# A change to a kernel

A Trainium2 kernel in Tile for eight cores. Each change is traced through the code before it is run; then its result is given, and at the end why.

## The inputs

From the reference program:

~~~python
D_MODEL = 2048
BATCH = 1
SEQ = 256
DEPTH = 2
GRID_W = 64
CTX_LEN = 256
N_MIXERS = 2
MIXER_MLA = 0
MIXER_FOURIER = 1
N_MLA_LAYERS = (DEPTH + 1) // 2
N_FNO_LAYERS = DEPTH // 2
N_HEADS = 16
Q_LORA = 512
KV_LORA = 512
QK_NOPE = 128
QK_ROPE = 64
V_DIM = 128
ROPE_BASE = 10000.0
Q_BLOCK = 128
SM_SCALE = (QK_NOPE + QK_ROPE) ** -0.5
FNO_GROUPS = 8
FNO_GROUP_DIM = D_MODEL // FNO_GROUPS
D_FF = 5632
CONV_W = 3
NORM_EPS = 1e-6
N_MOD = 6
kernel_name = "hybrid_mla_fnet_convffn_dit"
_drawn_inputs = setup_float32
def setup_float32(seed: int = 0) -> dict:
    key = jax.random.key(0)
    ks = jax.random.split(key, 20)
    nrm = jax.random.normal
    f32 = jnp.float32
    D = D_MODEL
    return {
        "x": nrm(ks[0], (BATCH, SEQ, D), f32),
        "c": nrm(ks[1], (BATCH, D), f32),
        "ctx": nrm(ks[2], (BATCH, CTX_LEN, D), f32),
        "c_ctx": nrm(ks[3], (D,), f32),
        "ada_w": nrm(ks[4], (DEPTH, D, N_MOD * D), f32) * D ** -0.5,
        "ada_b": nrm(ks[5], (DEPTH, N_MOD * D), f32) * 0.02,
        "norm1_g": 1.0 + 0.02 * nrm(ks[6], (DEPTH, D), f32),
        "norm2_g": 1.0 + 0.02 * nrm(ks[7], (DEPTH, D), f32),
        "mla_w_dqkv": nrm(ks[8], (N_MLA_LAYERS, D, Q_LORA + KV_LORA + QK_ROPE), f32) * D ** -0.5,
        "mla_q_norm_g": 1.0 + 0.02 * nrm(ks[9], (N_MLA_LAYERS, Q_LORA), f32),
        "mla_kv_norm_g": 1.0 + 0.02 * nrm(ks[10], (N_MLA_LAYERS, KV_LORA), f32),
        "mla_w_uq": nrm(ks[11], (N_MLA_LAYERS, Q_LORA, N_HEADS * (QK_NOPE + QK_ROPE)), f32) * Q_LORA ** -0.5,
        "mla_w_ukv": nrm(ks[12], (N_MLA_LAYERS, KV_LORA, N_HEADS * (QK_NOPE + V_DIM)), f32) * KV_LORA ** -0.5,
        "mla_w_o": nrm(ks[13], (N_MLA_LAYERS, N_HEADS * V_DIM, D), f32) * (N_HEADS * V_DIM) ** -0.5,
        "fno_w": nrm(ks[14], (N_FNO_LAYERS, D, D), f32) * D ** -0.5,
        "ffn_w_up": nrm(ks[15], (DEPTH, D, 2 * D_FF), f32) * D ** -0.5,
        "ffn_conv_w": nrm(ks[16], (DEPTH, CONV_W, 2 * D_FF), f32) * CONV_W ** -0.5,
        "ffn_conv_b": nrm(ks[17], (DEPTH, 2 * D_FF), f32) * 0.02,
        "ffn_w_down": nrm(ks[18], (DEPTH, D_FF, D), f32) * D_FF ** -0.5,
        "final_norm_g": 1.0 + 0.02 * nrm(ks[19], (D,), f32),
    }
def setup_float32(seed=0):
    import zlib
    import numpy as np
    out = dict(_drawn_inputs(seed))
    spreads = {}
    factors = {'norm1_g': 6.941,
     'norm2_g': 2.841,
     'mla_q_norm_g': 8.0,
     'mla_kv_norm_g': 8.0,
     'ffn_conv_b': 3.589,
     'final_norm_g': 2.922}
    for name, (base, spread) in spreads.items():
        noise = np.random.default_rng([zlib.crc32(name.encode()), seed]).standard_normal(out[name].shape)
        drawn = base * np.exp(spread * noise) if base else spread * noise
        out[name] = __import__('jax').numpy.asarray(drawn.astype(out[name].dtype))
    for name, factor in factors.items():
        out[name] = (out[name] * factor).astype(out[name].dtype)
    return out
def setup_inputs():
    return {k: jnp.asarray(v).astype(jnp.bfloat16) for k, v in setup_float32(0).items()}
~~~

## The kernel

This version passes the check below. Parts that the changes do not touch are left out, as marked.

~~~python
import numpy as np
import ml_dtypes
import concourse.bass as bass
import concourse.tile as tile
from concourse import mybir
BF = mybir.dt.bfloat16
F32 = mybir.dt.float32
F16 = mybir.dt.float16
ALU = mybir.AluOpType
ACTF = mybir.ActivationFunctionType
AX = mybir.AxisListType
DEP = mybir.DependencyInfo(mybir.DependencyClass.Sync, mybir.DependencyReason.DATA)
G8 = [list(range(8))]
A8 = ("core_a", "core_b", "hbm")
D = 2048
EPS = 1e-6
DFF = 5632
FF = DFF // 8
SM = 192 ** -0.5
CAP = 1100000
def input_shard_spec():
    return {
# ... lines 23 to 34 left out
def _tables():
# ... lines 36 to 54 left out
    C, S = np.cos(th) / 16.0, np.sin(th) / 16.0
# ... lines 56 to 60 left out
class _K:
    def __init__(self, tc, ins, outs):
        self.tc, self.nc, self.ins, self.outs = tc, tc.nc, ins, outs
        self.loads = []
        self.q = []
        self.pending = None
        self.ncoll = 0
    def load(self, out, in_):
        self.q.append((out, in_))
    def mark(self, name):
        self.q.append(name)
    def gate(self, ins, name):
        self.pending = ins
        self.pump(name)
    def pump(self, name):
        while True:
            e = self.q.pop(0)
            if isinstance(e, str):
                assert e == name, (e, name)
                return
            i = self.issue(*e)
            if self.pending is not None:
                self.tc.add_manual_dep(i.ins, self.pending.ins.name, DEP, reason="gate")
                self.pending = None
    def issue(self, out, in_):
# ... lines 86 to 89 left out
        tot = n
        for prev, m in reversed(self.loads):
            tot += m
            if tot > CAP:
                self.tc.add_manual_dep(i.ins, prev.ins.name, DEP, reason="window")
# ... lines 95 to 97 left out
    def coll(self, outs, sems):
        self.ncoll += 1
        return self.tc.collective(replica_groups=G8, shared_outs=outs, sems=sems)
    def run(self):
        tc, nc, ins = self.tc, self.nc, self.ins
        early_np, trig_np, late_np, sel_np = _tables()
        early_d = nc.inline_tensor(early_np, name="early_tab")
        trig_d = nc.inline_tensor(trig_np, name="trig_tab")
        late_d = nc.inline_tensor(late_np, name="late_tab")
        self.sel_d = nc.inline_tensor(sel_np, name="sel_tab")
        import contextlib
        with contextlib.ExitStack() as st:
            P = lambda name, bufs=1: st.enter_context(tc.sbuf_pool(name=name, bufs=bufs))
            self.cp = P("const")
            self.wp = P("weights")
            self.tp = P("work", 2)
            self.psp = st.enter_context(tc.psum_pool(name="ps", bufs=6))
            self.psm = st.enter_context(tc.psum_pool(name="psm", bufs=1))
            ET = mybir.EngineType
            with tc.manual_schedule(engines={ET.PE, ET.Activation, ET.DVE, ET.Pool, ET.SP}):
                self.body(early_d, trig_d, late_d)
    def mm(self, shape=(128, 512), dt=F32):
        return self.psp.tile(list(shape), dt, name="mm", tag="mm")
    def sm(self, shape, dt=F32):
        return self.psm.tile(list(shape), dt, name="smt", tag="smt", bufs=2)
    def warm(self, n):
        ps = self.sm([128, 256])
        for _ in range(int(2 * n)):
            self.nc.tensor.matmul(ps[:], self.fill[:, 0:128], self.fill[:], start=True, stop=True)
    def body(self, early_d, trig_d, late_d):
        tc, nc, ins = self.tc, self.nc, self.ins
        cp, wp, tp = self.cp, self.wp, self.tp
        V, A, T, PL = nc.vector, nc.scalar, nc.tensor, nc.gpsimd
        T_ = lambda shape, dt, name, tag=None: cp.tile(list(shape), dt, name=name, tag=tag or name)
# ... lines 132 to 140 left out
        PL.dma_start(out=rc_[0:16, :], in_=ins["c"].rearrange("o (k p) -> (o k) p", p=128))
        PL.dma_start(out=rc_[16:32, :], in_=ins["c_ctx"].rearrange("(k p) -> k p", p=128))
        A.dma_start(out=early[:], in_=early_d[:, :])
        rows = T_([28, 128], BF, "rows")
        rowsB = T_([14, 128], BF, "rowsB")
        PL.dma_start(out=rows[0:4, :], in_=ins["norm1_g"].rearrange("l (t p) -> (l t) p", p=128))
# ... lines 147 to 155 left out
        pls = [wp.tile([128, 8, 192 + 64 * i], F16, name=f"pl{i}", tag=f"dnw{i}", bufs=1) for i in range(2)]
        rc1 = [wp.tile([128, 8, 192 + 64 * i], F16, name=f"rc1{i}", tag="dnw2" if i else "late", bufs=1) for i in range(2)]
        G = {}
        ada = {}
        def load_ada(l, m, halves=None, brk=None, at=2):
            if halves:
                hs_ = [wp.tile([128, 8, 256], BF, name="adah", tag=t, bufs=1) for t in halves]
                sl = lambda k: (hs_[k // 8], k % 8)
            else:
                w = wp.tile([128, 16, 256], BF, name="adaw", tag="adaw", bufs=3)
                sl = lambda k: (w, k)
            src = ins["ada_w"][l, :, m * 2048 : (m + 1) * 2048][:, bass.ds(pid * 256, 256)]
            src = src.rearrange("(k p) n -> p k n", p=128)
            for q in range(4):
                t, o = sl(q * 4)
                if q == at and brk:
                    self.mark(brk)
                self.load(t[:, o : o + 4, :], src[:, q * 4 : q * 4 + 4, :])
            ada[l, m] = lambda k, c: sl(k)[0][:, sl(k)[1], c * 128 : (c + 1) * 128]
        load_ada(0, 1)
        wdq = wp.tile([128, 2, 1152], BF, name="wdq", tag="wdq", bufs=1)
# ... lines 177 to 180 left out
        wuq = wp.tile([128, 4, 512], BF, name="wuq")
        usrc = ins["mla_w_uq"].rearrange("o (t p) n -> p (o t) n", p=128)
        self.load(wuq[:, :, 0:384], usrc)
        wukv = wp.tile([128, 4, 512], BF, name="wukv", tag="wukv", bufs=1)
# ... lines 185 to 194 left out
        def load_col(w, src):
            for q in range(4):
                self.load(w[:, q * 4 : q * 4 + 4, :], src[:, q * 4 : q * 4 + 4, :])
        load_ada(0, 2)
        wo = wp.tile([128, 16, 256], BF, name="wo", tag="wo", bufs=1)
        wsrc = ins["mla_w_o"].rearrange("o (t p) n -> p (o t) n", p=128)
        load_ada(0, 4, brk='c')
# ... lines 202 to 204 left out
        dnt = wp.tile([128, 2048], BF, name="dnt")
        def load_up(l, g, marks={}):
            c0, n, vo = ((0, 256, 256), (256, 448, 512))[g]
            w = wp.tile([128, 16, vo + n], BF, name=f"up{g}", tag=f"up{g}", bufs=1)
            wv = w[:].rearrange("p (r t) n -> p t r n", t=2)
            m = (4, 2)[g]
            i = 0
            for t in range(2):
                for r0 in range(0, 8, m):
                    for h in range(2):
                        if i in marks:
                            self.mark(marks[i])
                        i += 1
                        src = ins["ffn_w_up"][l][:, h * DFF : (h + 1) * DFF][:, bass.ds(pid * FF + c0, n)]
                        src = src.rearrange("(r t p) n -> p t r n", t=2, p=128)[:, t, r0 : r0 + m, :]
                        self.load(wv[:, t, r0 : r0 + m, h * vo : h * vo + n], src)
            up[l, g] = w
        def load_dn(l):
            src = ins["ffn_w_down"][l]
            ws = []
            for jj in range(3):
                w = wp.tile([128, 2 if jj < 2 else 1, 2048], BF, name="dnw", tag=f"dnw{jj}", bufs=1)
                for q in range(2 if jj < 2 else 1):
                    j = jj * 2 + q
                    for c in range(2):
                        cs_ = slice(c * 1024, (c + 1) * 1024)
                        self.load(w[:, q, cs_], src[j * 128 : (j + 1) * 128, cs_])
                    ws.append(w[:, q, :])
            self.load(dnt[0:64, :], src[640:704, :])
            ws.append(dnt[:])
            dn[l] = ws
        ones = T_([128, 128], BF, "ones")
        V.memset(ones[:], 1.0)
        mhalf = T_([128, 4], F32, "mhalf")
# ... lines 239 to 266 left out
        n1g = lambda l: vec[:, 2 * l : 2 + 2 * l]
# ... lines 268 to 272 left out
        mods = {}
        gps = {}
        def gemv_mm(l, m, both=False):
            w = ada[l, m]
            n = 2 if both else 1
            ps = self.sm([128, 2, 2])
            for t in range(2):
                for k in range(16):
                    T.matmul(ps[:, t, 0:n], w(k, t), cs[:, k, 0:n],
                             start=k == 0, stop=k == 15)
            gps[l, m] = ps
        def gemv_add(l, m, both=False, out=None):
            ps = gps[l, m]
            o = out if out is not None else T_([128, 2, 2], F32, f"mod{l}{m}")
            b = adabv[:, l, m, :]
            if both:
                V.tensor_tensor(o[:], ps[:], b.unsqueeze(2).broadcast_to([128, 2, 2]), ALU.add)
            else:
                V.tensor_tensor(o[:, :, 0], ps[:, :, 0], b, ALU.add)
            mods[l, m] = o
            return o
        def gemv(l, m, both=False, out=None):
            gemv_mm(l, m, both)
            return gemv_add(l, m, both, out)
        def gvec(l, m, g, name, both=False, k=float(D) ** 0.5):
            o = mods[l, m]
            r = T_([128, 2, 2], F32, name)
            gs = T_([128, 2], F32, name + "s")
            V.tensor_scalar(gs[:], g, k, None, ALU.mult)
            for t in range(2):
                n = 2 if both else 1
                V.tensor_scalar(r[:, t, 0:n], o[:, t, 0:n], 1.0, gs[:, t : t + 1], ALU.add, ALU.mult)
            return r
# ... lines 306 to 324 left out
        gemv_add(0, 1, both=True)
# ... lines 326 to 332 left out
        with self.coll([r[:] for r in rc1] + [bpr[:]], 3) as cc:
            def wkv(t, c0):
                return wdq[:, t, c0 : c0 + 128]
            def dq(i, k):
                ev = A.copy if i else V.tensor_copy
                pl = pls[i]
                if k == 0:
                    ps = self.mm([128, 2, 256])
                    for j2 in range(2):
                        j = 2 * i + j2
                        for t in range(2):
                            T.matmul(ps[:, j2, :], wdq[:, t, j * 128 : (j + 1) * 128], hs[:, t, 256:512],
                                     start=t == 0, stop=t == 1)
                    ev(pl[:, :, 0:192].rearrange("p r (j f) -> p r j f", j=2)[:, :, :, 0:32],
                       ps[:].rearrange("p j (r i) -> p r j i", r=8))
                else:
                    ps = self.mm()
                    c0 = 512 + (2 * i + k - 1) * 128
                    for t in range(2):
                        T.matmul(ps[:], wkv(t, c0), hs[:, t, :], start=t == 0, stop=t == 1)
                    dst = pl[:, :, (k - 1) * 96 + 32 : k * 96] if k < 3 else pl[:, :, 192:256]
                    return ev(dst.rearrange("p r (g i) -> p r g i", g=2), v_kv(ps[:]))
            sstot = T_([128, 4], F32, "sstot")
# ... lines 356 to 358 left out
            V.tensor_scalar(r1l[:], sstot[:], 1.0 / D, EPS, ALU.mult, ALU.add)
            PL.tensor_copy(wdq[:, :, 1088:1152], wdq[:, :, 1024:1088])
            PL.tensor_tensor(r1t[:], r1l[:], mhalf[:], ALU.pow)
            incs = []
            for k in range(4):
                for i in ((1, 0) if k < 3 else (1,)):
                    last = dq(i, k)
                if k == 1:
# ... lines 367 to 378 left out
            def send1(i):
                incs.append(cc.remote_dma_broadcast_einops(rc1[i][:], pls[i][:], remote_sem=cc.sems[i],
                                                           rearrange="R p S f -> S p R f"))
            send1(0)
            xT = T_([128, 2, 256], BF, "xT")
            V.tensor_copy(xT[:], xps_[0][:])
            gemv_mm(0, 0, both=True)
            self.warm(5)
            shr = T_([128, 2, 2], F16, "shr")
            for v in range(2):
                V.tensor_tensor(shr[:, :, 1 - v], gps[0, 0][:, :, v], adabv[:, 0, 0, :], ALU.add)
            psB = self.sm([128, 14])
            for j in range(4):
                for t in range(2):
                    T.matmul(psB[:, 3 * j : 3 * j + 1], wdq[:, t, j * 128 : (j + 1) * 128], shr[:, t, 1:2],
                             start=t == 0, stop=t == 1)
            for j in range(5):
                c0 = 512 + j * 128
                o = 3 * j + 1 if j < 4 else 12
                for t in range(2):
                    T.matmul(psB[:, o : o + 2], wkv(t, c0), shr[:, t, :], start=t == 0, stop=t == 1)
            self.warm(1.5)
            bp = T_([128, 14], F16, "bp")
            last = V.tensor_copy(bp[:], psB[:])
            self.gate(last, 'c')
            incb = cc.remote_dma_broadcast_einops(bpr[:], bp[:], remote_sem=cc.sems[2], repeat="R p f -> S p R f")
            send1(1)
# ... lines 406 to 415 left out
            V.tensor_copy(epsr[:], psE[:])
            qrz = {}
            for h in range(2):
                qrz[h] = T_([128, 256], F16, f"qrz{h}")
                PL.memset(qrz[h][:], 0.0)
            PL.memset(act[64:128, 5, :], 0.0)
            PL.tensor_copy(wuq[:, :, 384:512].rearrange("p j (h f) -> p j h f", h=2),
                           wuq[:, :, 0:384].rearrange("p j (h f) -> p j h f", h=2)[:, :, :, 128:192])
            cc.wait_inc(cc.sems[0], inc0, acquire=[rc1[0][:]])
            cc.wait_inc(cc.sems[2], incb, acquire=[bpr[:]])
            cc.wait_inc(cc.sems[1], inc, acquire=[rc1[1][:]])
        load_ada(0, 3)
        load_up(0, 0, {4: 'd'})
        self.mark('e')
        load_up(0, 1)
        load_dn(0)
        load_ada(0, 5)
        load_ada(1, 1)
        load_ada(1, 0)
        late = wp.tile([128, 2048], BF, name="late", tag="late", bufs=1)
        self.load(late[:, 0:1024], late_d[:, :])
        fno = wp.tile([128, 16, 256], BF, name="fno", tag="wo", bufs=1)
        load_col(fno, ins["fno_w"].rearrange("o (t p) n -> p (o t) n", p=128))
        load_ada(1, 2, halves=("wdq", "wukv"))
        load_ada(1, 4, halves=("wuq", "adax"), brk='f', at=1)
        self.mark('g')
        load_ada(1, 3)
        self.mark('h')
        load_up(1, 0, {4: 'i'})
        load_up(1, 1)
        load_dn(1)
        load_ada(1, 5)
        self.mark('j')
        rc2 = T_([128, 8, 448], F16, "rc2", "B0")
        with self.coll([rc2[:]], 1) as cc:
            vps = self.sm([128, 14], BF)
            T.transpose(vps[:], rowsB[:, :], ident[0:14, 0:14])
            V.tensor_copy(vecB[:], vps[:])
            for g in range(3):
                base = 4 if g == 0 else 8
                V.tensor_copy(gg[:, :, g], vecB[:, base : base + 4])
            csq = T_([128, 384], BF, "csq")
# ... lines 458 to 481 left out
            V.tensor_scalar(r2l[:], psC[:], 1.0 / 512, epsr[:], ALU.mult, ALU.add)
            PL.tensor_tensor(r2[:], r2l[:], mhalf[0:96, 0:1], ALU.pow)
            psK = self.sm([128, 32])
            T.matmul(psK[:], rotT, krx[:], start=True, stop=True)
# ... lines 486 to 498 left out
            last = V.tensor_tensor(m2[:, 0:384].rearrange("p (j f) -> p j f", j=4),
                            cg[:].rearrange("p (j g) i -> p j (g i)", g=3),
                            psR[:].unsqueeze(1).broadcast_to([128, 4, 96]), ALU.mult)
            self.gate(last, 'd')
            inc = cc.remote_dma_broadcast_einops(rc2[:], m2[:], remote_sem=cc.sems[0], repeat="R p f -> S p R f")
            PL.memset(dnt[64:128, :], 0.0)
            cvr = T_([8, 1408], BF, "cvr", "S0")
            for (nm, r0, n) in (("ffn_conv_w", 0, 6), ("ffn_conv_b", 6, 2)):
                src = ins[nm]
                src = src.rearrange("l k (h f) -> (l k) h f", h=2) if n == 6 else src.rearrange("l (h f) -> l h f", h=2)
                PL.dma_start(out=cvr[r0 : r0 + n, 0:1280].rearrange("a (h f) -> a h f", h=2),
                             in_=src[:, :, bass.ds(gpid * FF, 640)])
                PL.dma_start(out=cvr[r0 : r0 + n, 1280:1408].rearrange("a (h f) -> a h f", h=2),
                             in_=src[:, :, bass.ds(gpid * FF + 640, 64)])
            cc.wait_inc(cc.sems[0], inc, acquire=[rc2[:]])
        def conv_vecs():
            cvv = T_([128, 11, 8], F32, "cvv")
            cvp = self.sm([128, 11, 8], BF)
            for ct in range(11):
                o = 1280 if ct == 10 else (ct % 2) * 640 + (ct // 2) * 128
                T.transpose(cvp[:, ct, :], cvr[:, o : o + 128], ident[0:8, 0:8])
            V.tensor_copy(cvv[:], cvp[:])
            self.cw = lambda l, k, ct: cvv[:, ct, l * 3 + k : l * 3 + k + 1]
            self.cb = lambda l, ct: cvv[:, ct, 6 + l : 7 + l]
            for l in range(2):
                csum[l] = T_([128, 11], F32, f"csum{l}")
                V.tensor_reduce(csum[l][:], cvv[:, :, l * 3 : l * 3 + 3], AX.X, ALU.add)
        csum = {}
        self.warm(9)
        ckvc = T_([128, 4, 8, 64], F16, "ckvc", "S1")
        for j in range(4):
            PL.tensor_copy(ckvc[:, j, :, :], rc2[:, :, j * 96 + 32 : j * 96 + 96])
        cq = lambda j: rc2[:, :, j * 96 : j * 96 + 32]
        ckv = lambda j: rc2[:, :, j * 96 + 32 : j * 96 + 96]
        qn, kn = {}, {}
        qr_ps = self.mm([128, 256])
        for j in range(4):
            T.matmul(qr_ps[:], wuq[:, j, 384:512], cq(j), start=j == 0, stop=j == 3)
        qr = T_([128, 256], F16, "qr")
        A.copy(qr[:], qr_ps[:])
        def qproj(h):
            ps = self.mm([128, 256])
            for j in range(4):
                T.matmul(ps[:], wuq[:, j, h * 192 : h * 192 + 128], cq(j), start=j == 0, stop=j == 3)
            qn[h] = T_([128, 256], F16, f"qn{h}")
            V.tensor_copy(qn[h][:], ps[:])
        def kproj(h):
            ps = self.mm()
            for j in range(4):
                T.matmul(ps[:], wukv[:, j, h * 256 : h * 256 + 128], ckv(j), start=j == 0, stop=j == 3)
            kn[h] = T_([128, 512], F16, f"kn{h}")
            A.copy(kn[h][:], ps[:])
        qproj(0)
        kproj(0)
        rot_ps = self.sm([128, 256])
        T.matmul(rot_ps[:], rotT, qr[:], start=True, stop=True)
        t1 = tp.tile([128, 256], F32, name="t1", bufs=1)
        t2 = tp.tile([128, 256], F32, name="t2", bufs=1)
        V.tensor_tensor(t1[:], qr[:], cosT, ALU.mult)
        V.tensor_tensor(t2[:], rot_ps[:], sinT, ALU.mult)
        for h in range(2):
            V.tensor_tensor(qrz[h][h * 64 : h * 64 + 64, :], t1[h * 64 : h * 64 + 64, :],
                            t2[h * 64 : h * 64 + 64, :], ALU.add)
        qproj(1)
        kproj(1)
        vt = T_([128, 4, 256], BF, "vt", "xtok")
        vr = lambda j: wukv[:, j, :].rearrange("p (h f) -> p h f", h=2)[:, :, 128:256]
        oall = [T_([128, 8, 256], BF, f"oall{h}", f"A{h}") for h in range(2)]
        om = [T_([128, 256], BF, f"om{h}") for h in range(2)]
        blocks = [(h, qt) for h in range(2) for qt in range(2)]
        pTs = [T_([128, 4, 256], BF, f"pTt{h}", f"pT{h}") for h in range(2)]
        pss, nms, ps_, dgs, pts = {}, {}, {}, {}, {}
        def scores(b):
            h, qt = b
            ps = self.mm()
            qs = slice(qt * 128, (qt + 1) * 128)
            T.matmul(ps[:], qn[h][:, qs], kn[h][:], start=True, stop=False)
            T.matmul(ps[:], qrz[h][:, qs], rc2[:, :, 384:448], start=False, stop=True)
            pss[b] = ps
        def soft1(b):
            mx = tp.tile([128, 1], F32, name="mx", bufs=4)
            V.tensor_reduce(mx[:], pss[b][:], AX.X, ALU.max)
            nm = tp.tile([128, 1], F32, name="nm", bufs=4)
            V.tensor_scalar(nm[:], mx[:], -SM, None, ALU.mult)
            p = tp.tile([128, 512], BF, name="p", bufs=4)
            su = tp.tile([128, 1], F32, name="su", bufs=4)
            A.activation(p[:], pss[b][:], ACTF.Exp, bias=nm[:], scale=SM, accum_out=su[:])
            ps_[b], nms[b] = p, su
        def soft2(b):
            ri = tp.tile([128, 1], F32, name="ri", bufs=4)
            V.reciprocal(ri[:], nms[b][:])
            dg = tp.tile([128, 128], BF, name="dg", bufs=4)
            V.tensor_scalar(dg[:], ident, ri[:], None, ALU.mult)
            dgs[b] = dg
        def soft3(b):
            h, qt = b
            pt = self.mm([128, 4, 128])
            for kt in range(4):
                T.matmul(pt[:, kt, :], ps_[b][:, kt * 128 : (kt + 1) * 128], dgs[b][:], start=True, stop=True)
            pts[b] = pt
        def soft4(b):
            h, qt = b
            qs = slice(qt * 128, (qt + 1) * 128)
            (A.copy if qt else V.tensor_copy)(pTs[h][:, :, qs], pts[b][:])
        vps_ = {}
        def vproj(kp):
            ps = self.mm([128, 2, 256])
            for k2 in range(2):
                kt = kp * 2 + k2
                for j in range(4):
                    T.matmul(ps[:, k2, :], ckvc[:, j, 2 * kt : 2 * kt + 2, :], vr(j),
                             start=j == 0, stop=j == 3)
            vps_[kp] = ps
        def vcopy(kp):
            A.copy(vt[:, kp * 2 : kp * 2 + 2, :], vps_[kp][:])
        with self.coll([o[:] for o in oall], 2) as cc:
            for b in blocks:
                scores(b)
            vproj(0)
            vproj(1)
            def pv(h):
                ops = self.mm([128, 256])
                for kt in range(4):
                    T.matmul(ops[:], vt[:, kt, h * 128 : (h + 1) * 128], pTs[h][:, kt, :], start=kt == 0, stop=kt == 3)
                last = A.copy(om[h][:], ops[:])
                if h:
                    self.gate(last, 'e')
                return cc.remote_dma_broadcast_einops(oall[h][:], om[h][:], remote_sem=cc.sems[h],
                                                      repeat="R p f -> S p R f")
# ... lines 628 to 637 left out
            soft2((1, 0))
            soft4((0, 0))
            soft3((1, 0))
            gemv_mm(0, 2)
            soft4((0, 1))
            soft2((1, 1))
            soft3((1, 1))
            pv(0)
            gemv_mm(0, 4)
            soft4((1, 0))
            soft4((1, 1))
            inc = pv(1)
            gemv_add(0, 2)
            gemv_add(0, 4)
            G2 = gvec(0, 4, n2g(0), "G2_0")
            gemv(0, 3)
            conv_vecs()
            self.warm(1.5)
            for h in range(2):
                cc.wait_inc(cc.sems[h], inc, acquire=[oall[h][:]])
        A.activation(dum[:, 3:4], dum[:, 2:3], ACTF.Silu)
        def colproj(w, src, pp, done):
            for h in range(2):
                for t in range(2):
                    for r in range(8):
                        T.matmul(pp[t][:], w[:, 2 * r + h, t * 128 : (t + 1) * 128], src[h][:, r, :],
                                 start=h == 0 and r == 0, stop=h == 1 and r == 7)
                    if h:
                        done(t)
        cw_ = lambda *a: self.cw(*a)
        cb_ = lambda *a: self.cb(*a)
        def ssq_tok(sq):
            ps = self.sm([128, 2])
            for s in range(2):
                for t in range(2):
                    T.matmul(ps[:, s : s + 1], sq[:, t, s * 128 : (s + 1) * 128], ones[:, 0:1],
                             start=t == 0, stop=t == 1)
            return ps
        def rstd_tok(view, name):
            tot = T_([128, 2], F32, name + "t")
            V.tensor_reduce(tot[:], view.rearrange("p r s -> p s r"), AX.X, ALU.add)
            r = T_([128, 2], F32, name)
            tote = T_([128, 2], F32, name + "e")
            V.tensor_scalar(tote[:], tot[:], D * EPS, None, ALU.add)
            PL.tensor_tensor(r[:], tote[:], mhalf[:, 0:2], ALU.pow)
            return r
        def ffn(l, proj, g1, res, x, Gm, gate, out, gap1, gap2, post, late_gate=None, tail=None):
            pay = [T_([128, 258], BF, f"h2p{l}{t}") for t in range(2)]
            for t in range(2):
                V.memset(pay[t][:, 257:258], 0.0)
            rcv = [T_([128, 8, 258], BF, f"h2r{l}{t}", f"{'BA'[l]}{t}") for t in range(2)]
            ssr_ = T_([128, 8, 2], BF, f"ssr{l}")
            rG = T_([128, 2, 256], F32, f"rG{l}", "pT0")
            gG = T_([128, 2, 1], F32, f"gG{l}")
            V.tensor_tensor(gG[:], g1[:, :, 0:1], Gm[:, :, 0:1], ALU.mult)
            for t in range(2):
                V.tensor_scalar(rG[:, t, :], res(t), Gm[:, t, 0:1], None, ALU.mult)
            if l == 0:
                for t in range(2):
                    V.tensor_copy(pay[t][:, 256:257], mods[l, 3][:, t, 0:1])
            ssy = T_([128, 2], BF, f"ssy{l}")
            sq = tp.tile([128, 2, 256], BF, name="sqx", tag="sqx")
            with self.coll([r[:] for r in rcv] + [ssr_[:]], 3) as cc:
                pp = [self.mm([128, 256]) for _ in range(2)]
                incs = []
                def done(t):
                    V.scalar_tensor_tensor(pay[t][:, 0:256], pp[t][:], gG[:, t, :], rG[:, t, :], ALU.mult, ALU.add)
                    if l == 1 and t == 0:
                        gemv(l, 3)
                        for t2 in range(2):
                            V.tensor_copy(pay[t2][:, 256:257], mods[l, 3][:, t2, 0:1])
                    incs.append(cc.remote_dma_broadcast_einops(rcv[t][:], pay[t][:], remote_sem=cc.sems[t],
                                                               repeat="R p f -> S p R f"))
                    V.scalar_tensor_tensor(x[:, t, :], pp[t][:], g1[:, t, 0:1], res(t), ALU.mult, ALU.add)
                    A.activation(sq[:, t, :], x[:, t, :], ACTF.Square)
                proj(pp, done)
                inc = incs[0]
                self.warm(2)
                ps = ssq_tok(sq)
                self.gate(V.tensor_copy(ssy[:], ps[:]), 'fj'[l])
                inc2 = cc.remote_dma_broadcast_einops(ssr_[:], ssy[:], remote_sem=cc.sems[2], repeat="R p f -> S p R f")
                for t in range(2):
                    cc.wait_inc(cc.sems[t], inc, acquire=[rcv[t][:]])
                cc.wait_inc(cc.sems[2], inc2, acquire=[ssr_[:]])
            for f in gap1:
                f()
            if tail:
                for t in range(2):
                    V.tensor_scalar(xF[:, t, :], x[:, t, :], fg[:, t : t + 1], None, ALU.mult)
            rt = rstd_tok(ssr_[:], f"rf{l}")
            dgf = T_([128, 2, 128], F32, f"dgf{l}", "dgf")
            for s in range(2):
                V.tensor_scalar(dgf[:, s, :], ident, rt[:, s : s + 1], None, ALU.mult)
            sv, ups = {}, {}
            def up_mm(ct, t):
                if t == 0:
                    ups[ct] = self.mm([128, 257])
                g, o = (0, (ct % 2) * 256 + (ct // 2) * 128) if ct < 4 else (1, 384 if ct == 10 else (ct % 2) * 512 + (ct // 2 - 2) * 128)
                w = up[l, g]
                for r in range(8):
                    T.matmul(ups[ct][:], w[:, 2 * r + t, o : o + 128], rcv[t][:, r, 0:257],
                             start=t == 0 and r == 0, stop=t == 1 and r == 7)
# ... lines 740 to 744 left out
            rb = T_([128, 256], F32, f"rb{l}", "kn1")
            A.copy(rb[:], rps[:])
            st = {}
            def conv1(ct):
                ps = ups[ct]
                v = tp.tile([128, 258], F32, name="vt_", bufs=3)
                V.tensor_tensor(v[:, 1:257], ps[:, 0:256], rb[:], ALU.mult)
                V.tensor_scalar(v[:, 0:258:257], ps[:, 256:257].broadcast_to([128, 2]), -1.0, None, ALU.mult)
                bb = tp.tile([128, 1], F32, name="bb", bufs=4)
                V.scalar_tensor_tensor(bb[:], ps[:, 256:257], csum[l][:, ct : ct + 1], cb_(l, ct), ALU.mult, ALU.add)
                a0 = tp.tile([128, 256], F32, name="a0", bufs=3)
                A.activation(a0[:], v[:, 1:257], ACTF.Identity, scale=cw_(l, 1, ct), bias=bb[:])
                st[ct] = (v, a0)
            def conv2(ct):
                v, a0 = st[ct]
                a1 = tp.tile([128, 256], F32, name="a1", bufs=2)
                V.scalar_tensor_tensor(a1[:], v[:, 0:256], cw_(l, 0, ct), a0[:], ALU.mult, ALU.add)
                a2 = tp.tile([128, 256], BF, name="a2", bufs=5)
                V.scalar_tensor_tensor(a2[:], v[:, 2:258], cw_(l, 2, ct), a1[:], ALU.mult, ALU.add)
                sv[ct] = a2
                if ct == 10:
                    sg = tp.tile([64, 256], BF, name="sgt", bufs=1)
                    A.activation(sg[:], a2[64:128, :], ACTF.Silu)
                    sv["g"] = sg
                elif ct % 2:
                    sg = tp.tile([128, 256], BF, name="sg", bufs=2)
                    A.activation(sg[:], a2[:], ACTF.Silu)
                    sv["g"] = sg
            def conv3(ct):
                if ct == 10:
                    V.tensor_tensor(act[0:64, 5, :], sv[10][0:64, :], sv["g"][:], ALU.mult)
                elif ct % 2:
                    V.tensor_tensor(act[:, ct // 2, :], sv[ct - 1][:], sv["g"][:], ALU.mult)
            for ct in range(13):
                if ct == 7:
                    PL.tensor_copy(up[l, 1][:, :, 448:512], up[l, 1][:, :, 896:960])
                if ct < 11:
                    if ct == 4:
# ... lines 783 to 800 left out
            SL = ((0, slice(0, 256)), (1, slice(0, 128)), (1, slice(128, 256)))
            def ysum_mm(i, s=None):
                sl = SL[i][1]
                cs_ = slice(s * 128, s * 128 + 128) if s is not None else slice(0, sl.stop - sl.start)
                ps = self.mm([128, cs_.stop - cs_.start])
                for r in range(8):
                    T.matmul(ps[:], ident, parts[i][1][:, r, cs_], start=r == 0, stop=r == 7)
                sums[i, s] = (SL[i][0], cs_ if s is not None else sl, ps)
            def ysum_ev(i, s=None):
                t, sl, ps = sums[i, s]
                V.scalar_tensor_tensor(out[:, t, sl], ps[:], gate[:, t, 0:1], x[:, t, sl], ALU.mult, ALU.add)
                post(t, sl)
            def ysum(i, s=None):
                ysum_mm(i, s)
                ysum_ev(i, s)
            with self.coll([p[1] for p in parts] + (tail.outs if tail else []), 8 if tail else 3) as cc:
                dps, incs = {}, []
                def send(i):
                    incs.append(cc.remote_dma_broadcast_einops(parts[i][1], parts[i][0], remote_sem=cc.sems[i],
                                                               rearrange="R p S f -> S p R f"))
                def down_mm(t, s2, js):
                    if js[0] == 0:
                        dps[s2] = self.mm([128, 2, 256])
                    ps = dps[s2]
                    for q in range(2):
                        f0 = (s2 * 2 + q) * 256 + t * 128
                        for j in js:
                            T.matmul(ps[:, q, :], Wd[j][:, f0 : f0 + 128], act[:, j, :],
                                     start=j == 0 and q == 0, stop=j == 5 and q == 1)
                for s2 in range(4):
                    down_mm(0, s2, (0, 1, 2, 3))
                if l == 0:
                    PL.tensor_scalar(late[:, 1024:1536].rearrange("p (t n) -> p t n", t=2),
                                     late[:, 0:1024].rearrange("p (t n) -> p t n", t=2)[:, :, 256:512], -1.0, None, ALU.mult)
                if late_gate:
                    late_gate()
                for s2 in range(4):
                    down_mm(0, s2, (4, 5))
                    (V.tensor_copy if s2 % 2 else A.copy)(yp[:, s2 * 2 : s2 * 2 + 2, :], dps[s2][:])
                send(0)
                for u in range(2):
                    for s4 in range(2):
                        ps = self.mm([128, 4, 128])
                        for q in range(4):
                            f0 = (s4 * 4 + q) * 256 + 128
                            for j in range(6):
                                T.matmul(ps[:, q, :], Wd[j][:, f0 : f0 + 128], act[:, j, u * 128 : (u + 1) * 128],
                                         start=j == 0, stop=j == 5)
                        last = (V.tensor_copy if s4 % 2 else A.copy)(yp1[:, u, s4 * 4 : s4 * 4 + 4, :], ps[:])
                    send(1 + u)
                if l == 0:
                    self.gate(last, 'g')
                cc.wait_inc(cc.sems[0], incs[0], acquire=[parts[0][1]])
                if tail:
                    cc.wait_inc(cc.sems[1], incs[1], acquire=[parts[1][1]])
                    ysum_mm(0, 0)
                    tail.xg(sums[0, 0])
                    ysum_mm(1)
                    tail.xg(sums[1, None])
                    ysum_mm(0, 1)
                    tail.send(cc, 0)
                    tail.xg(sums[0, 1])
                    ysum_ev(0, 0)
                    tail.send(cc, 1)
                    ysum_ev(1)
                    ysum_ev(0, 1)
                    cc.wait_inc(cc.sems[2], incs[2], acquire=[parts[2][1]])
                    ysum_mm(2)
                    tail.ssq(cc, 0)
                    ysum_ev(2)
                    tail.xg(sums[2, None])
                    tail.ssq(cc, 1)
                    tail.send(cc, 2)
                    tail.finish(cc)
                    return
                ysum(0)
                for f in gap2:
                    f()
                cc.wait_inc(cc.sems[1], incs[1], acquire=[parts[1][1]])
                ysum(1)
                cc.wait_inc(cc.sems[2], incs[2], acquire=[parts[2][1]])
            ysum(2)
        x1 = T_([128, 2, 256], F32, "x1")
        x2 = T_([128, 2, 256], F32, "x2")
        def mod1(m, g=None):
            def f():
                gemv(1, m)
                if g is not None:
                    G[m] = gvec(1, m, g, f"G{m}b")
            return f
        gemv5 = T_([128, 2, 2], F32, "mod05")
        hf = T_([128, 2, 256], BF, "hf", "dgf")
        shf = T_([128, 2], BF, "shf")
        sqf = tp.tile([128, 2, 256], BF, name="sqx", tag="sqx")
        def hf_ev(t):
            V.tensor_scalar(hf[:, t, :], x2[:, t, :], G[1][:, t, 0:1], None, ALU.mult)
        def post0(t, sl):
            A.activation(sqf[:, t, sl], x2[:, t, sl], ACTF.Square)
        ffn(0, lambda *a: colproj(wo, oall, *a), mods[0, 2], lambda t: xT[:, t, :], x1, G2, gemv5, x2,
            [], [mod1(1, n1g(1)), lambda: hf_ev(0)], post0, lambda: gemv(0, 5, out=gemv5))
        sspay = T_([128, 2], BF, "sspay")
        ssr = T_([128, 8, 2], BF, "ssr")
        with self.coll([ssr[:]], 1) as cc:
            hf_ev(1)
            ps = ssq_tok(sqf)
            self.gate(V.tensor_copy(sspay[:], ps[:]), 'h')
            inc = cc.remote_dma_broadcast_einops(ssr[:], sspay[:], remote_sem=cc.sems[0], repeat="R p f -> S p R f")
            cc.wait_inc(cc.sems[0], inc, acquire=[ssr[:]])
        csd = late[:, 0:1024].rearrange("p (t n) -> p t n", t=2)
        nsn = late[:, 1024:1536].rearrange("p (t n) -> p t n", t=2)
        dps = []
        for s in range(2):
            ps = self.mm()
            for t in range(2):
                T.matmul(ps[:], hf[:, t, s * 128 : (s + 1) * 128], csd[:, t, :], start=t == 0, stop=t == 1)
            dps.append(ps)
        gemv_mm(1, 0)
        gemv_mm(1, 2)
        rtf = rstd_tok(ssr[:], "rtf")
        tv2 = lambda ap, t: ap.rearrange("p (c n) -> p c n", c=2)[:, :, t * 128 : (t + 1) * 128]
        abt = [T_([128, 2, 2, 128], BF, f"ab{t}", ("hs", "xtok")[t]) for t in range(2)]
        for t in range(2):
            V.tensor_scalar(abt[t][:, 1, :, :], tv2(dps[1][:], t), rtf[:, 1:2], None, ALU.mult)
            A.activation(abt[t][:, 0, :, :], tv2(dps[0][:], t), ACTF.Copy, scale=rtf[:, 0:1])
            if t == 0:
                gemv_add(1, 0)
                V.tensor_scalar(shf[:], mods[1, 0][:, :, 0], 16.0, None, ALU.mult)
        fm = [T_([128, 256], BF, f"fm{t}") for t in range(2)]
        fall = [T_([128, 8, 256], BF, f"fall{t}", f"B{t}") for t in range(2)]
        with self.coll([f[:] for f in fall], 2) as cc:
            for t in range(2):
                ps = self.mm([128, 256])
                for s in range(2):
                    T.matmul(ps[:], abt[t][:, s, 0, :], csd[:, s, 0:256], start=s == 0, stop=False)
                    T.matmul(ps[:], abt[t][:, s, 1, :], nsn[:, s, :],
                             start=False, stop=False)
                for k in range(2):
                    T.matmul(ps[:, 0:1], csd[:, k, t * 128 : (t + 1) * 128], shf[:, k : k + 1],
                             start=False, stop=k == 1)
                last = A.copy(fm[t][:], ps[:])
                if t:
                    self.gate(last, 'i')
                inc = cc.remote_dma_broadcast_einops(fall[t][:], fm[t][:], remote_sem=cc.sems[t],
                                                     repeat="R p f -> S p R f")
            for t in range(2):
                cc.wait_inc(cc.sems[t], inc, acquire=[fall[t][:]])
        gemv_add(1, 2)
        mod1(4, n2g(1))()
        self.warm(3)
        x3 = T_([128, 2, 256], F32, "x3", "x1")
        x4 = T_([128, 2, 256], F32, "x4", "x2")
        mod15 = T_([128, 2, 2], F32, "mod15")
        fg = T_([128, 2], F32, "fg")
        V.tensor_scalar(fg[:], vecB[:, 12:14], float(D) ** 0.5, None, ALU.mult)
        xg = T_([128, 2, 256], BF, "xg", "trig")
        sqe = tp.tile([128, 2, 256], BF, name="sqx", tag="sqx")
        gF = T_([128, 2], F32, "gF")
        xF = T_([128, 2, 256], F32, "xF", "pT1")
        def tail_prep():
            gemv(1, 5, out=mod15)
            V.tensor_tensor(gF[:], mod15[:, :, 0], fg[:], ALU.mult)
        def post1(t, sl):
            A.activation(sqe[:, t, sl], x4[:, t, sl], ACTF.Square)
        fsp = [T_([128, 2], BF, f"fsp{s}") for s in range(2)]
        fsr = [T_([128, 8, 2], BF, f"fsr{s}") for s in range(2)]
        fp = [T_([128, 256 if i == 0 else 128], BF, f"fpay{i}", ("om0", "om1", "fm0")[i]) for i in range(3)]
        fr = [wp.tile([128, 8, 256 if i == 0 else 128], BF, name=f"frcv{i}", tag=("wo", "late", "wuq")[i], bufs=1)
              for i in range(3)]
# ... lines 969 to 972 left out
        class Tail:
            outs = [f[:] for f in fsr] + [f[:] for f in fr]
            def xg(_, e):
                t, sl, ps = e
                V.scalar_tensor_tensor(xg[:, t, sl], ps[:], gF[:, t : t + 1], xF[:, t, sl], ALU.mult, ALU.add)
            def send(_, cc, i):
                ts = (range(2), (0,), (1,))[i]
                sl = slice(128, 256) if i else slice(0, 128)
                tps = self.mm([128, 128 * len(ts)], BF)
                for n, t in enumerate(ts):
                    T.transpose(tps[:, n * 128 : (n + 1) * 128], xg[:, t, sl], ident)
                (V.tensor_copy if i == 2 else A.copy)(fp[i][:], tps[:])
                fin[i] = cc.remote_dma_broadcast_einops(fr[i][:], fp[i][:], remote_sem=cc.sems[3 + i], repeat="R p f -> S p R f")
            def ssq(_, cc, s):
                ps = self.sm([128, 1])
                for t in range(2):
                    T.matmul(ps[:], sqe[:, t, s * 128 : (s + 1) * 128], ones[:, 0:1], start=t == 0, stop=t == 1)
                V.tensor_copy(fsp[s][:, 0:1], ps[:])
                fin[3 + s] = cc.remote_dma_broadcast_einops(fsr[s][:], fsp[s][:], remote_sem=cc.sems[6 + s], repeat="R p f -> S p R f")
            def finish(_, cc):
                for s in range(2):
                    cc.wait_inc(cc.sems[6 + s], fin[3 + s], acquire=[fsr[s][:]])
                    tot = T_([128, 1], F32, f"rtlt{s}")
                    V.tensor_reduce(tot[:], fsr[s][:], AX.XY, ALU.add)
                    V.tensor_scalar(tot[:], tot[:], D * EPS, None, ALU.add)
                    rt = T_([128, 1], F32, f"rtl{s}")
                    PL.tensor_tensor(rt[:], tot[:], mhalf[:, 0:1], ALU.pow)
                    ots = [T_([128, 4, 256], BF, f"ot{s}{c}", f"{'SA'[c]}{s}") for c in range(2)]
                    for i in ((0,), (1, 2))[s]:
                        cc.wait_inc(cc.sems[3 + i], fin[i], acquire=[fr[i][:]])
                        fs_ = slice(0, 256) if i == 0 else slice((i - 1) * 128, i * 128)
                        for c in range(2):
                            cr = slice(4 * c, 4 * c + 4)
                            V.tensor_scalar(ots[c][:, :, fs_], fr[i][:, cr, :], rt[:], None, ALU.mult)
                            if i != 1:
                                (A if c else nc.sync).dma_start(out=od[:, s, cr, :], in_=ots[c][:])
        ffn(1, lambda *a: colproj(fno, fall, *a), mods[1, 2], lambda t: x2[:, t, :], x3, G[4], mod15, x4,
            [], [], post1, tail_prep, Tail())
def kernel(tc: tile.TileContext, ins: dict, outs: list) -> None:
    _K(tc, ins, outs).run()
~~~

## The check

Each version is built for the chip and then run in the instruction-level simulator with its race detector on. The run must end, and the outputs must be finite and agree with the reference within bounds. A version can fail by a data race, a semaphore race, a deadlock, NaN or inf, wrong values, a read of memory that it has not written, or a refusal by the build. The simulator fills memory that was never written with NaN and refuses most reads of bytes that still belong to an earlier tile. Tile gives a tile its slot at its first write; tiles of one tag take their slots in the order in which the code first writes them, while other ready work may be reordered; a deadlock over slots is found when the kernel is built.

## Change 1, to the kernel above

~~~diff
--- before.py
+++ after.py
@@ -436,11 +436,9 @@
         self.load(late[:, 0:1024], late_d[:, :])
         fno = wp.tile([128, 16, 256], BF, name="fno", tag="wo", bufs=1)
         load_col(fno, ins["fno_w"].rearrange("o (t p) n -> p (o t) n", p=128))
-        load_ada(1, 2, halves=("wdq", "wukv"))
-        load_ada(1, 4, halves=("wuq", "adax"), brk='f', at=1)
-        self.mark('g')
-        load_ada(1, 3)
-        self.mark('h')
+        load_ada(1, 2, halves=("wdq", "wukv"), brk='f', at=3)
+        load_ada(1, 4, halves=("wuq", "adax"), brk='g')
+        load_ada(1, 3, brk='h')
         load_up(1, 0, {4: 'i'})
         load_up(1, 1)
         load_dn(1)
@@ -541,7 +539,7 @@
             for j in range(4):
                 T.matmul(ps[:], wuq[:, j, h * 192 : h * 192 + 128], cq(j), start=j == 0, stop=j == 3)
             qn[h] = T_([128, 256], F16, f"qn{h}")
-            V.tensor_copy(qn[h][:], ps[:])
+            (A.copy if h else V.tensor_copy)(qn[h][:], ps[:])
         def kproj(h):
             ps = self.mm()
             for j in range(4):
@@ -557,10 +555,9 @@
         V.tensor_tensor(t1[:], qr[:], cosT, ALU.mult)
         V.tensor_tensor(t2[:], rot_ps[:], sinT, ALU.mult)
         for h in range(2):
-            V.tensor_tensor(qrz[h][h * 64 : h * 64 + 64, :], t1[h * 64 : h * 64 + 64, :],
+            (PL if h else V).tensor_tensor(qrz[h][h * 64 : h * 64 + 64, :], t1[h * 64 : h * 64 + 64, :],
                             t2[h * 64 : h * 64 + 64, :], ALU.add)
         qproj(1)
-        kproj(1)
         vt = T_([128, 4, 256], BF, "vt", "xtok")
         vr = lambda j: wukv[:, j, :].rearrange("p (h f) -> p h f", h=2)[:, :, 128:256]
         oall = [T_([128, 8, 256], BF, f"oall{h}", f"A{h}") for h in range(2)]
@@ -612,7 +609,10 @@
         def vcopy(kp):
             A.copy(vt[:, kp * 2 : kp * 2 + 2, :], vps_[kp][:])
         with self.coll([o[:] for o in oall], 2) as cc:
-            for b in blocks:
+            for b in blocks[:2]:
+                scores(b)
+            kproj(1)
+            for b in blocks[2:]:
                 scores(b)
             vproj(0)
             vproj(1)
@@ -644,6 +644,7 @@
             soft3((1, 1))
             pv(0)
             gemv_mm(0, 4)
+            conv_vecs()
             soft4((1, 0))
             soft4((1, 1))
             inc = pv(1)
@@ -651,8 +652,7 @@
             gemv_add(0, 4)
             G2 = gvec(0, 4, n2g(0), "G2_0")
             gemv(0, 3)
-            conv_vecs()
-            self.warm(1.5)
+            self.warm(3)
             for h in range(2):
                 cc.wait_inc(cc.sems[h], inc, acquire=[oall[h][:]])
         A.activation(dum[:, 3:4], dum[:, 2:3], ACTF.Silu)
@@ -681,7 +681,7 @@
             V.tensor_scalar(tote[:], tot[:], D * EPS, None, ALU.add)
             PL.tensor_tensor(r[:], tote[:], mhalf[:, 0:2], ALU.pow)
             return r
-        def ffn(l, proj, g1, res, x, Gm, gate, out, gap1, gap2, post, late_gate=None, tail=None):
+        def ffn(l, proj, g1, res, x, Gm, gate, out, gap1, gap2, gap3, post, late_gate=None, tail=None):
             pay = [T_([128, 258], BF, f"h2p{l}{t}") for t in range(2)]
             for t in range(2):
                 V.memset(pay[t][:, 257:258], 0.0)
@@ -854,19 +854,19 @@
                 if tail:
                     cc.wait_inc(cc.sems[1], incs[1], acquire=[parts[1][1]])
                     ysum_mm(0, 0)
+                    ysum_ev(0, 0)
                     tail.xg(sums[0, 0])
                     ysum_mm(1)
+                    ysum_ev(1)
                     tail.xg(sums[1, None])
                     ysum_mm(0, 1)
+                    tail.ssq(cc, 0)
                     tail.send(cc, 0)
                     tail.xg(sums[0, 1])
-                    ysum_ev(0, 0)
+                    ysum_ev(0, 1)
                     tail.send(cc, 1)
-                    ysum_ev(1)
-                    ysum_ev(0, 1)
                     cc.wait_inc(cc.sems[2], incs[2], acquire=[parts[2][1]])
                     ysum_mm(2)
-                    tail.ssq(cc, 0)
                     ysum_ev(2)
                     tail.xg(sums[2, None])
                     tail.ssq(cc, 1)
@@ -878,6 +878,8 @@
                     f()
                 cc.wait_inc(cc.sems[1], incs[1], acquire=[parts[1][1]])
                 ysum(1)
+                for f in gap3:
+                    f()
                 cc.wait_inc(cc.sems[2], incs[2], acquire=[parts[2][1]])
             ysum(2)
         x1 = T_([128, 2, 256], F32, "x1")
@@ -897,7 +899,7 @@
         def post0(t, sl):
             A.activation(sqf[:, t, sl], x2[:, t, sl], ACTF.Square)
         ffn(0, lambda *a: colproj(wo, oall, *a), mods[0, 2], lambda t: xT[:, t, :], x1, G2, gemv5, x2,
-            [], [mod1(1, n1g(1)), lambda: hf_ev(0)], post0, lambda: gemv(0, 5, out=gemv5))
+            [], [mod1(1, n1g(1)), lambda: hf_ev(0)], [mod1(0)], post0, lambda: gemv(0, 5, out=gemv5))
         sspay = T_([128, 2], BF, "sspay")
         ssr = T_([128, 8, 2], BF, "ssr")
         with self.coll([ssr[:]], 1) as cc:
@@ -914,17 +916,14 @@
             for t in range(2):
                 T.matmul(ps[:], hf[:, t, s * 128 : (s + 1) * 128], csd[:, t, :], start=t == 0, stop=t == 1)
             dps.append(ps)
-        gemv_mm(1, 0)
-        gemv_mm(1, 2)
+        V.tensor_scalar(shf[:], mods[1, 0][:, :, 0], 16.0, None, ALU.mult)
+        self.warm(5)
         rtf = rstd_tok(ssr[:], "rtf")
         tv2 = lambda ap, t: ap.rearrange("p (c n) -> p c n", c=2)[:, :, t * 128 : (t + 1) * 128]
         abt = [T_([128, 2, 2, 128], BF, f"ab{t}", ("hs", "xtok")[t]) for t in range(2)]
         for t in range(2):
             V.tensor_scalar(abt[t][:, 1, :, :], tv2(dps[1][:], t), rtf[:, 1:2], None, ALU.mult)
             A.activation(abt[t][:, 0, :, :], tv2(dps[0][:], t), ACTF.Copy, scale=rtf[:, 0:1])
-            if t == 0:
-                gemv_add(1, 0)
-                V.tensor_scalar(shf[:], mods[1, 0][:, :, 0], 16.0, None, ALU.mult)
         fm = [T_([128, 256], BF, f"fm{t}") for t in range(2)]
         fall = [T_([128, 8, 256], BF, f"fall{t}", f"B{t}") for t in range(2)]
         with self.coll([f[:] for f in fall], 2) as cc:
@@ -944,7 +943,7 @@
                                                      repeat="R p f -> S p R f")
             for t in range(2):
                 cc.wait_inc(cc.sems[t], inc, acquire=[fall[t][:]])
-        gemv_add(1, 2)
+        gemv(1, 2)
         mod1(4, n2g(1))()
         self.warm(3)
         x3 = T_([128, 2, 256], F32, "x3", "x1")
@@ -990,13 +989,16 @@
                 V.tensor_copy(fsp[s][:, 0:1], ps[:])
                 fin[3 + s] = cc.remote_dma_broadcast_einops(fsr[s][:], fsp[s][:], remote_sem=cc.sems[6 + s], repeat="R p f -> S p R f")
             def finish(_, cc):
+                rts = []
                 for s in range(2):
                     cc.wait_inc(cc.sems[6 + s], fin[3 + s], acquire=[fsr[s][:]])
                     tot = T_([128, 1], F32, f"rtlt{s}")
                     V.tensor_reduce(tot[:], fsr[s][:], AX.XY, ALU.add)
                     V.tensor_scalar(tot[:], tot[:], D * EPS, None, ALU.add)
-                    rt = T_([128, 1], F32, f"rtl{s}")
-                    PL.tensor_tensor(rt[:], tot[:], mhalf[:, 0:1], ALU.pow)
+                    rts.append(T_([128, 1], F32, f"rtl{s}"))
+                    PL.tensor_tensor(rts[s][:], tot[:], mhalf[:, 0:1], ALU.pow)
+                for s in range(2):
+                    rt = rts[s]
                     ots = [T_([128, 4, 256], BF, f"ot{s}{c}", f"{'SA'[c]}{s}") for c in range(2)]
                     for i in ((0,), (1, 2))[s]:
                         cc.wait_inc(cc.sems[3 + i], fin[i], acquire=[fr[i][:]])
@@ -1007,6 +1009,6 @@
                             if i != 1:
                                 (A if c else nc.sync).dma_start(out=od[:, s, cr, :], in_=ots[c][:])
         ffn(1, lambda *a: colproj(fno, fall, *a), mods[1, 2], lambda t: x2[:, t, :], x3, G[4], mod15, x4,
-            [], [], post1, tail_prep, Tail())
+            [], [], [], post1, tail_prep, Tail())
 def kernel(tc: tile.TileContext, ins: dict, outs: list) -> None:
     _K(tc, ins, outs).run()
~~~

### Trace

1. Inventory, in diff order.
   - Load queue: ada(1,2) gets `brk='f', at=3`; ada(1,4) gets `brk='g'` at quarter 2; ada(1,3) gets `brk='h'` at quarter 2. Tags: wdq, wukv, wuq, adax, adaw.
   - `qn[1]` evacuation moves from V to A. The `qrz[1]` add moves to Pool.
   - `kproj(1)` moves between scores of head 0 and head 1; PSUM tag "mm".
   - `conv_vecs()` moves up, to just after `gemv_mm(0, 4)`; PSUM tag "smt". Warm 1.5 becomes 3.
   - `ffn` gains `gap3`; layer 0 passes `[mod1(0)]`.
   - Tail: `ysum_ev` and `ssq(cc, 0)` come earlier.
   - `gemv_mm(1,0)`, `gemv_mm(1,2)` and `gemv_add(1,0)` leave the Fourier block. `shf` is computed earlier, `warm(5)` is added, and `gemv(1, 2)` replaces its add.
   - `finish` splits into two loops, with `rts` as a list.

2. Load marks. Does `assert e == name` still hold? The old order was f (inside ada(1,4)), g, h, i. The new order is f (before quarter 3 of ada(1,2)), g (before quarter 2 of ada(1,4)), h (before quarter 2 of ada(1,3)), i. The gates are called as `'fj'[l]` for layer 0, then 'g', 'h', 'i'. The sequence of names is unchanged, so the assertion closes.

3. Are weights read before their load is queued? `mod1(0)` in `gap3` runs after gate 'g', and ada(1,0) is queued well before 'f'. ada(1,4) quarters 2 and 3 now go out at gate 'h', and `mod1(4, ...)` follows gate 'i'. ada(1,3) quarters 2 and 3 go out at 'i', and `gemv(l, 3)` for l=1 is later still. ada(1,2) ends after 'f' and is read by `gemv(1, 2)` after 'i'. All reads come after their writes in code, so Tile orders them.

4. Reused slots: ada(1,2) takes wdq and wukv, and ada(1,4) quarters 0 and 1 take wuq. Their readers are `kproj`, `vproj` and `qproj`, all before gate 'f'. The new place of `kproj(1)` is inside the attention collective, well before it. This closes with the order of those calls.

5. `qn[1]` on A reads PSUM into fp16 SBUF, which the PSUM access table allows. The Pool add reads t1 and t2 and writes qrz, all SBUF tiles, so Pool's lack of PSUM access is not touched. Partitions 64 to 127 are the same on every operand.

6. "mm" has six slots. After `qproj(1)` come scores (0,0), (0,1), then `kproj(1)`, scores (1,0), (1,1), `vproj(0)`, `vproj(1)`. At `vproj(1)` the long-lived holders are four scores and `vproj(0)`, five in all, so it is the sixth. It needs kproj(1)'s or an earlier slot back, and `A.copy(kn[h][:], ps[:])` stands ahead of the softmax work in A's code order and needs only PE work already ahead. `kn[1]` is written by that copy before scores (1,0) reads it. No cycle here.

7. "smt" around the moved `conv_vecs()`. The pool has this one printed tag, with `bufs=2`: two slots, and with six "mm" banks that makes all eight banks. Trip by trip:
   - `gemv_mm(0, 2)`: `ps = self.sm([128, 2, 2])`, kept in `gps[0, 2]`. Its only printed reader is `V.tensor_tensor(o[:, :, 0], ps[:, :, 0], b, ALU.add)` in `gemv_add(0, 2)`.
   - `gemv_mm(0, 4)`: the second slot, read by `gemv_add(0, 4)`.
   - `conv_vecs()`: `cvp = self.sm([128, 11, 8], BF)`, a third tile, first written by `T.transpose(cvp[:, ct, :], ...)`.

   Both earlier tiles are still unread at that point in the code, since `gemv_add(0, 2)` stands after `inc = pv(1)`.

8. Can the third tile get a slot? The first transpose waits for the release of `gps[0, 2]`, which needs `gemv_add(0, 2)` on V. In V's code order the instructions between are `V.tensor_copy(cvv[:], cvp[:])`, the `csum` reductions, `soft4((1, 0))`, and then the add. That copy reads cvp, so it waits for the transposes. The chain is transpose → slot → `gemv_add(0, 2)` → behind `V.tensor_copy(cvv[:], cvp[:])` on V → transpose. It is a cycle.

9. Could V run the add before the copy? Other ready work may in general be reordered, and the add's inputs are ready. But the whole body runs under `tc.manual_schedule(engines={ET.PE, ET.Activation, ET.DVE, ET.Pool, ET.SP})`, which names DVE and PE, so the written order is read as the order of both queues. The Trainium skill says the VectorE queue is strict FIFO, so the chip does not reorder it either. Left-out lines 628 to 637 come before `gemv_mm(0, 2)` and cannot release a tile written after them.

10. Did the old order have the same shape? There the sequence was `gemv_mm(0,2)`, `gemv_mm(0,4)`, `gemv_add(0,2)`, `gemv_add(0,4)`, `gemv(0,3)`, `conv_vecs()`. Both slots had readers ahead on V before the third tile. Likewise, near `psB`, `gps[0,0]` is read by the `shr` adds first. The move removes this property at one place.

11. `gap3`: `gemv(1, 0)` takes one smt tile and reads it at once. The Fourier block's `shf` reads `mods[1, 0]`, set by that call. `warm(5)` takes one tile without a reader, and `gemv(1, 2)` is paired again. No third live tile arises.

12. Tail: `ssq(cc, 0)` reads sqe columns 0:128 for both t. They are written through `post` by `ysum_ev(0, 0)` (t=0) and `ysum_ev(1)` (t=1, slice 0:128), both now earlier. `ssq(cc, 1)` needs `ysum_ev(0, 1)` and `ysum_ev(2)`, both ahead of it. Every `sums` key is filled before use.

13. `finish`: sems 6 and 7 are waited on before 3, 4 and 5. Their increments come from sends already issued before `tail.finish(cc)`, and each wait still precedes its own read. `rts[s]` is filled before the second loop.

14. Weighing: the only fault found is the smt cycle of steps 7 and 8. It depends on no timing, only on code order being kept on V, and would be met while slots are assigned at build. The remaining doubt is whether the builder would let V's add overtake. The forecast is a deadlock.

Verdict before the run: it deadlocks (chance of passing: 8 in 100).

### Result

The version deadlocked.

~~~text
concourse.bass_interp.DeadlockException: Deadlock detected!
Tile smt_784 (needed by I-785, InstMatmult from kernel.py::517) is waiting for a slot of tag 'smt' (without tag= or offset=, a tile's tag is its name) of pool 'psm' (bufs=2); all of that tag's slots are held by smt_700, smt_750.
If the tiles on a line above must be live at the same time, raise bufs= for their tag or give some of them another tag.
Core 0, ins I-786, InstMatmult from kernel.py::517 deadlocked waiting for instruction I-785, InstMatmult from kernel.py::517 to start in instruction I-786
Core 0, ins I-787, InstMatmult from kernel.py::517 deadlocked waiting for instruction I-785, InstMatmult from kernel.py::517 to start in instruction I-787
Core 0, ins I-789, InstMatmult from kernel.py::517 deadlocked waiting for instruction I-786, InstMatmult from kernels/tile_own_5
~~~

## Trying a fix

Step 8's cycle: smt_784 fits cvp, its transposes counting to kernel.py::517; smt_700 and smt_750 are gps[0, 2] and gps[0, 4]. The message is cut at its end. A repair must put gemv_add(0, 2) ahead of the early conv_vecs() on V, freeing one slot.

~~~diff
--- before.py
+++ after.py
@@ -645,9 +645,9 @@
             pv(0)
             gemv_mm(0, 4)
+            gemv_add(0, 2)
             conv_vecs()
             soft4((1, 0))
             soft4((1, 1))
             inc = pv(1)
-            gemv_add(0, 2)
             gemv_add(0, 4)
             G2 = gvec(0, 4, n2g(0), "G2_0")
~~~

The add waits only for matmuls already ahead on PE, so its slot returns before the transposes. At most two smt tiles are live; gemv(0, 3) then finds cvp and gps[0, 4] both read ahead of it on V. No tile or bank is added. The remaining risk is a second fault in the parts that the deadlock hid: the Pool add, gap3, the load marks or the tail. Counted through, they close, so a pass is likely. Chance of passing: 86 in 100.

The patched version passed the check.

The run confirms that the one moved line frees a slot in time and that no second fault stands behind it in this check; the patched version was not run on a chip. The patch cures the fault and keeps every part of the change. It gives up little: on V, `gemv_add(0, 2)` now comes before the `cvv` copy and `soft4((1, 0))`. No other printed place needs the same mend. The try's "must" is too strict: the message names two holders, and the last read of either one, `gemv_add(0, 4)` as well as `gemv_add(0, 2)`, would free a slot if it stood ahead of `conv_vecs()` on V.

## Why change 1 failed

The deciding rule is that, when both slots hold tiles still to be read, a third `smt` tile needs the last read of one of them to run without it: here, with all these reads on V, that read has to stand ahead of the third tile's own read. It comes from `tag="smt", bufs=2` and from the order that `manual_schedule` keeps. Before the change `gemv_add(0, 2)`, `gemv_add(0, 4)` and `gemv(0, 3)` all stood ahead of `conv_vecs()`, and that order protected it.

On a chip. The build stops while the instructions are being ordered, so no program exists and nothing reaches a chip.

The trace in hindsight. The forecast was right. Steps 7 and 8 decided it, and the message confirms the third tile and the two holders.

Step 4 is false: "Their readers are `kproj`, `vproj` and `qproj`". The `wdq` slot is read by `dq`, through `wkv` too, by the Pool copy into its columns 1088:1152 and by the `psB` matmuls. `wuq` is also read by the `qr_ps` matmul and the Pool copy into its columns 384:512. All of these come before gate 'f', so the step's conclusion stands.

Step 9 rested on reading `manual_schedule` as keeping the written order, which no printed line defines. Both results fit that reading, and the first settles the doubt in step 14 whether V's add could overtake.

The trace named no second fault, and the pass of the patched version shows none in this check.

To carry over. When a block that takes a tile of a shared tag is moved up in a manually scheduled body, count the tiles of its tag that are still unread at the new place. If they fill the tag's slots, check that the last use of one of them (its last read, or its last write if nothing reads it) can run without the block: it must not stand behind the block's own instructions on its engine, nor depend on work that is queued behind the block.
